# A change to a kernel

A Trainium2 kernel in Tile. Each change is traced through the code before it is run; then its result is given, and at the end why.

## The inputs

From the reference program:

~~~python
D_MODEL = 1024
BATCH = 1
SEQ = 256
DEPTH = 2
GRID_W = 64
MEM_LEN = 256
HEAD_DIM = 64
DA_HEADS = 4
DA_VDIM = 2 * HEAD_DIM
DA_QK = DA_HEADS * 2 * HEAD_DIM
DA_V = DA_HEADS * DA_VDIM
Q_BLOCK = 128
NA_HEADS = 8
NA_W = NA_HEADS * HEAD_DIM
NA_WIN_ROWS = 8
NA_WIN_COLS = 16
NA_QCOLS = 16
NA_KCOLS = 32
SC_W = 512
SC_K = 3
N_BRANCH = 3
BRANCH_W = 512
IN_SPLITS = (DA_QK, DA_QK, DA_V, NA_W, NA_W, NA_W, SC_W, SC_W, SC_W, N_BRANCH * D_MODEL)
IN_COLS = 7680
XA_HEADS = 4
XA_DIM = D_MODEL // XA_HEADS
D_FF = 2816
FFN_K = 3
ROPE_THETA = 10000.0
LN_EPS = 1e-5
D_MIX = D_MODEL
POOL_WIDTH = D_MIX // 4
POOL_WINDOWS = (2, 4, 8, 16)
POOL_GROUP = POOL_WIDTH // len(POOL_WINDOWS)
MOBA_WIDTH = D_MIX // 4
MOBA_HEADS = MOBA_WIDTH // HEAD_DIM
MOBA_BLOCK = 256
MOBA_TOPK = 3
MOBA_QCHUNK = 32
DIL_WIDTH = D_MIX // 4
DIL_HEADS = DIL_WIDTH // HEAD_DIM
DILATIONS = ((128, 1), (512, 4), (2048, 16))
CONV_WIDTH = D_MIX - POOL_WIDTH - MOBA_WIDTH - DIL_WIDTH
CONV_KERNEL = 31
def setup_inputs(seed=0):
    out = dict(first_inputs(seed))
    for name, value in second_inputs(seed + 1).items():
        if name != "x":
            out[name + "_2"] = value
    return out
def setup_inputs(seed=0):
    import zlib
    import numpy as np
    out = dict(_drawn_inputs(seed))
    spreads = {}
    factors = {'lam_q1': 6.622,
     'lam_q2': 4.96,
     'lam_k2': 7.276,
     'subln_g': 24.818,
     'rpb': 38.629,
     'ffn_conv_b': 8.0,
     'conv_b_2': 6.724,
     'conv_ln_b_2': 8.0}
    for name, (base, spread) in spreads.items():
        noise = np.random.default_rng([zlib.crc32(name.encode()), seed]).standard_normal(out[name].shape)
        drawn = base * np.exp(spread * noise) if base else spread * noise
        out[name] = __import__('jax').numpy.asarray(drawn.astype(out[name].dtype))
    for name, factor in factors.items():
        out[name] = (out[name] * factor).astype(out[name].dtype)
    return out
~~~

## The kernel

This version passes the check below. Parts that the changes do not touch are left out, as marked.

~~~python
import math
from contextlib import ExitStack
import numpy as np
import concourse.bass as bass
import concourse.tile as tile
from concourse import mybir
from concourse.masks import make_identity
from concourse._compat import with_exitstack
F32 = mybir.dt.float32
F32R = mybir.dt.float32r
I32 = mybir.dt.int32
AF = mybir.ActivationFunctionType
# ... lines 13 to 17 left out
DFF = 2816
NFF = DFF // 128
# ... lines 20 to 79 left out
def pack_weights(I):
# ... lines 81 to 98 left out
    def cols(w, c0, nk=8):
        return w[:, c0:c0 + 128].reshape(nk, 128, 128).transpose(1, 0, 2)
    out = np.empty((len(ORDER), 128, 2048), np.float32)
    for i, e in enumerate(ORDER):
# ... lines 103 to 131 left out
        elif kind == "BK":
            w, _ = sel(n, l)
# ... lines 134 to 138 left out
C_FF, C_SC, C_CV, C_CB, C_PS, C_PW, N_COLS = 0, 176, 200, 324, 328, 332, 588
def pack_cols(I):
    c = np.zeros((128, N_COLS), np.float32)
    for l in range(DEPTH):
# ... lines 143 to 147 left out
        c[:, C_PS + 2 * l:C_PS + 2 * l + 2] = I["pool_scale_2"][l].reshape(2, 128).T
# ... lines 149 to 156 left out
def constants():
# ... lines 158 to 160 left out
    rope = np.stack([np.cos(ang), np.sin(ang)], 1).reshape(2, 128, 2, 32).transpose(1, 0, 2, 3)
# ... lines 162 to 166 left out
    c1 = np.concatenate([rope.reshape(128, 128), namask, np.broadcast_to(inv2, (128, 8))], 1).astype(np.float32)
    d = t[:, None] - t[None, :]
    cm = np.where(d >= 0, 0.0, NEG)
    mult = ((d >= 0) & (d <= 128)).astype(int) + ((d >= 0) & (d % 4 == 0)) + ((d >= 0) & (d % 16 == 0))
# ... lines 171 to 177 left out
    return c1, c2, c3
class Gen:
    def __init__(self, nc, tc, T, ctx):
        self.nc, self.tc, self.T, self.ctx = nc, tc, T, ctx
        P = lambda name, bufs, **k: ctx.enter_context(tc.tile_pool(name=name, bufs=bufs, **k))
        self.p_stg = P("stg", 5)
        self.p_hl = P("hl", NHL)
        self.p_one = P("one", 1)
        self.p_xT = P("xT", 1)
        self.p_ring = P("ring", 23)
        self.p_tmp = P("tmp", 8)
# ... lines 189 to 196 stand in the diff
        self.n_split = 0
        self.stg = {}
        self.hl = {}
        self.lead = 5
# ... lines 201 to 206 stand in the diff
    def tmp(self, shape, dt=F32):
        return self.p_tmp.tile(shape, dt, tag="tmp", name=self.nm("tmp"))
    def ring(self, shape, dt=F32):
        return self.p_ring.tile(shape, dt, tag="ring", name=self.nm("ring"))
    def pair(self):
        return self.ring([128, 2, 256], F32R)
    def sm(self, n):
        t = self.p_sm.tile([128, 8], F32, tag="sm", name=self.nm("sm"))
# ... lines 215 to 223 stand in the diff
        if i >= 2 * len(ORDER):
            return
        t = self.p_stg.tile([128, 1024], F32, tag="stg", name=self.nm("stg"))
        self.nc.sync.dma_start(t, self.T["wpack"][i // 2, :, (i % 2) * 1024:(i % 2) * 1024 + 1024])
        self.stg[i] = t
        self.n_dma += 1
    def split_w(self):
        i = self.n_split
        s = self.stg.pop(i)
        h = self.p_hl.tile([128, 1024], F32R, tag="wh", name=self.nm("wh"))
        l = self.p_hl.tile([128, 1024], F32R, tag="wl", name=self.nm("wl"))
        self.nc.scalar.copy(h, s)
# ... lines 236 to 239 left out
    def pump(self, upto):
        if self.floor is not None:
            upto = min(upto, self.floor + NHL - 1)
        while self.n_split <= min(upto, 2 * len(ORDER) - 1):
# ... lines 244 to 248 left out
    def take(self, key, part):
        assert ORDER[self.cur // 2] == key and self.cur % 2 == part, (ORDER[self.cur // 2], key, part)
        self.pump(self.cur + self.lead)
        r = self.hl.pop(self.cur)
        self.cur += 1
# ... lines 254 to 270 stand in the diff
    def mm3(self, out, lh, ll, rh, rl, start, stop):
        mm = self.nc.tensor.matmul
        mm(out, lh, rh, start=start, stop=False)
        mm(out, lh, rl, start=False, stop=False)
        mm(out, ll, rh, start=False, stop=stop)
    def half_A(self, key, part, out, x, nk=8):
        h, l = self.take(key, part)
        for s in range(8 // nk):
            for k in range(nk):
                c = (s * nk + k) * 128
                xp = x(k)
                self.mm3(out[:, s, :] if nk < 8 else out, h[:, c:c + 128], l[:, c:c + 128], xp[:, 0, :], xp[:, 1, :],
                         k == 0, k == nk - 1)
    def chunk_A(self, key, x, step=True, pool=None):
        ps = (pool or self.acc)()
        p3 = ps.rearrange("p (a b) -> p a b", a=2)
        for s in range(2):
            self.half_A(key, s, p3[:, s, :], x)
            if step:
                self.step()
        return p3
    def group_B(self, keys, x, step=True, ncol=512):
        ps = [self.acc() for _ in range(2)]
        nh = 1024 // ncol
        i, n = 0, len(keys) * 2 * nh
        for key in keys:
            for part in range(2):
                h, l = self.take(key, part)
                for kk in range(nh):
                    xp = x(i)
                    w = slice(kk * ncol, kk * ncol + ncol)
                    for t in range(2):
                        ts = slice(t * 128, t * 128 + 128)
                        o = ps[t][:, :ncol]
                        mm = self.nc.tensor.matmul
                        mm(o, xp[:, 0, ts], h[:, w], start=(i == 0), stop=False)
                        mm(o, xp[:, 0, ts], l[:, w], start=False, stop=False)
                        mm(o, xp[:, 1, ts], h[:, w], start=False, stop=(i == n - 1))
                    i += 1
                if step is True or step == (key[-1], part):
                    self.step()
        return ps
    def group_Bt(self, keys, x, between):
        ps = [self.acc() for _ in range(2)]
# ... lines 315 to 321 left out
        for t in range(2):
            ts = slice(t * 128, t * 128 + 128)
# ... lines 324 to 332 left out
    def run_BK(self, keys, x, after_t0, mid=None):
        b = [[self.acc() for _ in range(2)] for _ in range(2)]
        n = 2 * len(keys)
        held = []
        mm = self.nc.tensor.matmul
        def one(t, c, h, l, i):
            xp = x(i)
            ts = slice(t * 128, t * 128 + 128)
# ... lines 341 to 365 left out
    def split_to(self, dst_h, dst_l, src, scale=None):
        nc = self.nc
        if scale is None:
            nc.scalar.copy(dst_h, src)
            nc.vector.tensor_sub(dst_l, src, dst_h.bitcast(F32))
        else:
            nc.scalar.activation(dst_h, src, AF.Copy, scale=scale)
            nc.vector.scalar_tensor_tensor(dst_l, src, scale, dst_h.bitcast(F32), op0=ALU.mult, op1=ALU.subtract)
# ... lines 374 to 380 left out
    def rstd(self, v, eps, scale=1.0):
# ... lines 382 to 384 left out
        nc.vector.tensor_scalar(a, v, scale, eps, op0=ALU.mult, op1=ALU.add)
# ... lines 386 to 390 left out
    def ln_chain(self, xs, sums, g, b):
        nc = self.nc
        nm, ns, ss, a = self.sm(1), self.sm(1), self.sm(2), self.sm(1)
# ... lines 394 to 416 left out
    def transpose_in(self, t, halves, xT):
        nc = self.nc
        for c in range(2):
            p = self.tp()
            for j in range(4):
                nc.tensor.transpose(p[:, j * 128:j * 128 + 128], halves[c][:, j * 128:j * 128 + 128], self.ident)
            p3 = p.rearrange("p (a b) -> p a b", a=4)
            ts = slice(t * 128, t * 128 + 128)
            self.split_to(xT[:, 4 * c:4 * c + 4, 0, ts], xT[:, 4 * c:4 * c + 4, 1, ts], p3)
    def new_xT(self):
        return self.p_xT.tile([128, 8, 2, 256], F32R, tag="xT", name=self.nm("xT"))
# ... lines 428 to 444 left out
    def comb_ln(self, v, ps, s):
        self.nc.vector.scalar_tensor_tensor(v, v, ALPHA, ps, op0=ALU.mult, op1=ALU.add, accum_out=s)
# ... lines 447 to 449 left out
    def rms_end(self, keys, x, scale, gap, final=False):
        nc = self.nc
        g = self.bcast_rows(gap, D)
        def comb(v, ps, s=None):
            nc.vector.scalar_tensor_tensor(v, ps, scale, v, op0=ALU.mult, op1=ALU.add)
# ... lines 455 to 461 left out
                nc.sync.dma_start(self.T["out"][0, t * 128:t * 128 + 128, c * 512:c * 512 + 512], out[c])
        finish(1, self.run_BK(keys, x, lambda banks: finish(0, banks)))
        return None, None
# ... lines 465 to 471 stand in the diff
                yield
                continue
# ... lines 474 to 499 stand in the diff
                nc.vector.reciprocal(rd, d["den"])
# ... lines 501 to 506 stand in the diff
                if d["nk"][0] == 256:
                    nc.scalar.copy(PT, d["tp"])
                else:
                    nc.scalar.copy(PT[:, 0], d["tp"][:, 0])
                    nc.scalar.copy(PT[:, 1, 1], d["tp"][:, 1, 1])
                d["PT"] = PT
            if line[1]:
                d = line[1]
                nk = d["nk"]
                sc3 = d["sc"].rearrange("p (a b) -> p a b", a=2)
                mx, nmx, den = self.sm(2), self.sm(2), self.sm(2)
                Pt = self.tmp([128, 2, 256])
# ... lines 519 to 521 left out
                else:
                    src = Pt
                    for m in range(2):
                        nc.vector.tensor_tensor_reduce(out=Pt[:, m, :nk[m]], in0=sc3[:, m, :nk[m]], in1=d["bias"](m), op0=ALU.add,
                                                       op1=ALU.max, scale=1.0, scalar=-3e38, accum_out=mx[:, m:m + 1])
                nc.vector.tensor_scalar(nmx, mx, -1.0, None, op0=ALU.mult)
                for m in range(2):
# ... lines 529 to 534 stand in the diff
    def norm_plain(self, Pt, rd, nk):
        for m in range(2):
            self.nc.vector.tensor_scalar(Pt[:, m, :nk[m]], Pt[:, m, :nk[m]], rd[:, m:m + 1], None, op0=ALU.mult)
        return Pt
    def heads_unit(self, qT, kT, v, i, bias, nk, dst, vc, done=None):
        nc = self.nc
        r = slice(64 * i, 64 * i + 64)
        def A(sc):
            for t in range(2):
                nc.tensor.matmul(sc[:, t, :nk[t]], qT[r, t * 128:t * 128 + 128], kT[r, :nk[t]], start=True, stop=True)
        def C(PT, o):
            full = nk[0] == 256
            vs = slice(vc + 64 * i, vc + 64 * i + 64)
            nc.tensor.matmul(o[r, :256], v[0][:, vs], PT[:, 0, :, :].rearrange("p a b -> p (a b)"), start=True, stop=False)
            if full:
                nc.tensor.matmul(o[r, :256], v[1][:, vs], PT[:, 1, :, :].rearrange("p a b -> p (a b)"), start=False, stop=True)
            else:
                nc.tensor.matmul(o[r, 128:256], v[1][:, vs], PT[:, 1, 1, :], start=False, stop=True)
        def post(o):
            self.split_to(dst[r, 0, :], dst[r, 1, :], o[r, :256])
            if done:
                done()
        return dict(A=A, C=C, post=post, nk=nk, bias=bias, norm=self.norm_plain)
    def setup(self):
# ... lines 559 to 561 left out
        self.ident = one.tile([128, 128], F32, name="ident")
        self.mhalf = one.tile([128, 8], F32, name="mhalf")
        self.cols = one.tile([128, N_COLS], F32, name="cols")
# ... lines 565 to 567 left out
        self.c1 = one.tile([128, 200], F32, name="c1")
    def first(self, ctx):
# ... lines 570 to 574 left out
        mraw = [self.ring([128, 2, 256]) for _ in range(4)]
# ... lines 576 to 583 left out
        for _ in range(3):
# ... lines 585 to 637 left out
    def small_setup2(self):
# ... lines 639 to 651 left out
        parts.append(rest)
        M = 12582912.0
        r = ang
        for rnd in range(2):
# ... lines 656 to 658 left out
            nc.vector.tensor_scalar(kh, r, 1.0 / (two_pi * 4096.0), M, op0=ALU.mult, op1=ALU.add)
            nc.vector.tensor_scalar(kh, kh, M, 4096.0, op0=ALU.subtract, op1=ALU.mult)
            nc.vector.tensor_scalar(k, r, 1.0 / two_pi, None, op0=ALU.mult)
            nc.vector.tensor_sub(kl, k, kh)
            nc.vector.tensor_scalar(kl, kl, M, None, op0=ALU.add)
            nc.vector.tensor_scalar(kl, kl, M, None, op0=ALU.subtract)
            yield
            for c in parts:
                yield
                for q in (kh, kl):
                    nc.vector.scalar_tensor_tensor(r, q, -c, r, op0=ALU.mult, op1=ALU.add)
        yield
# ... lines 671 to 674 left out
        for j in range(2):
            nc.scalar.activation(self.cs2[:, :, 0, 8 * j:8 * j + 8], self.trig[:, 1], AF.Sin, bias=hp, scale=-1.0)
        nc.scalar.activation(self.cs2[:, :, 1, 0:8], r, AF.Sin, scale=-1.0)
        nc.scalar.activation(self.cs2[:, :, 1, 8:16], r, AF.Sin)
    def xk(self, l, cs, done=None):
        for c in cs:
            ps = self.chunk_A(("A", "xa_k", l, c), lambda k: self.memT[:, k, :, :])
            self.nc.scalar.copy(self.KT[:, 2 * c:2 * c + 2, :], ps)
            if done is not None:
                self.defer(1, lambda c=c: done.append(c))
    def xv(self, l, g, step=True):
        ps = self.group_B([("B", "xa_v", l, g, i) for i in range(2)], lambda k: self.memT[:, k, :, :], step)
        r = []
        for t in range(2):
            v = self.ring([128, 512])
            self.nc.scalar.copy(v, ps[t])
            r.append(v)
        return r
# ... lines 693 to 709 stand in the diff
        ps = self.group_Bt([("B", "vb", l, 0, i) for i in range(2)], x, tr1)
        vb = [self.ring([128, 512]) for _ in range(2)]
        nc.scalar.copy(vb[0], ps[0])
        nc.vector.tensor_copy(vb[1], ps[1])
        qbT, kbT = [], []
        for n, lst, scale in (("qb", qbT, 0.125), ("kb", kbT, 1.0)):
            for c in range(2):
                ps = self.chunk_A(("A", n, l, c), x)
                t = self.ring([128, 2, 256])
                nc.scalar.activation(t, ps, AF.Copy, scale=scale)
                lst.append(t)
        if l == 0:
            self.small_setup(self.lamr)
        yb = [self.pair() for _ in range(4)]
        units = []
        na_m = self.c1[:, 128:192]
        bias = {}
        def na_bias(hp):
            if hp not in bias:
                b = pna.tile([128, 2, 384], F32, tag="nab", name=self.nm("nab"))
                nc.gpsimd.dma_start(b, T["rpb"][l, hp])
                b4 = b.rearrange("p h (r c) -> p (h r) c", c=64)
                nc.gpsimd.tensor_tensor(b4, b4, na_m[:, None, :].to_broadcast([128, 12, 64]), op=ALU.add)
# ... lines 733 to 736 left out
        for hp in range(4):
            for i in range(2):
                units.append(self.heads_unit(qbT[hp // 2][:, hp % 2, :], kbT[hp // 2][:, hp % 2, :], vb, i, na(hp, i),
                                             [256, 256], yb[hp], 128 * hp))
        qkaT = [[], []]
# ... lines 742 to 748 stand in the diff
            def A(sc):
                q, k = qkaT[0][h // 2], qkaT[1][h // 2]
                for t in range(2):
                    nc.tensor.matmul(sc[:, t, :], q[r, h % 2, t * 128:t * 128 + 128], k[r, h % 2, :], start=True, stop=True)
            def norm(Pt, rd, nk):
                if m == 0:
                    first[h] = self.norm_plain(Pt, rd, nk)
                    return None
                r2 = self.sm(2)
                nc.vector.tensor_scalar(r2, rd, self.lam[:, l:l + 1], -1.0, op0=ALU.mult, op1=ALU.mult)
                w = first[h]
                for t in range(2):
                    nc.vector.scalar_tensor_tensor(w[:, t, :], Pt[:, t, :], r2[:, t:t + 1], w[:, t, :], op0=ALU.mult, op1=ALU.add)
                return w
            def C(PT, o):
                for t in range(2):
                    for c in range(2):
                        nc.tensor.matmul(o[:, t * 128:t * 128 + 128], PT[:, c, t, :], va[c][:, h * 128:h * 128 + 128],
                                         start=(c == 0), stop=(c == 1))
            def post(o):
                y = self.tmp([128, 2, 128])
                ya_nat[h] = y
                nc.scalar.copy(y, o[:, :256].rearrange("p (a b) -> p a b", a=2))
                ss = self.sm(2)
                for t in range(2):
                    sq = self.tmp([128, 128])
                    nc.scalar.activation(sq, y[:, t, :], AF.Square, accum_out=ss[:, t:t + 1])
                rr = self.rstd(ss, LN_EPS, 1.0 / 128)
                for t in range(2):
                    nc.vector.scalar_tensor_tensor(y[:, t, :], y[:, t, :], rr[:, t:t + 1], self.subg[:, l, :], op0=ALU.mult, op1=ALU.mult)
            def post2():
# ... lines 780 to 791 stand in the diff
                units.append(diff_unit(h, m))
        side = self.attend(units)
        self.sides.append(side)
# ... lines 795 to 815 stand in the diff
        nc.vector.tensor_copy(va[1], ps[1])
        yc = []
        for c in range(2):
            ps = self.chunk_A(("A", "gc", l, c), x)
            gc = self.tmp([128, 2, 256])
            nc.scalar.copy(gc, ps)
            ps = self.chunk_A(("A", "hc", l, c), x)
            nc.vector.tensor_tensor(gc, ps, gc, op=ALU.mult)
            y = self.tmp([128, 2, 256])
            for s in range(2):
                w = lambda j: self.cols[:, C_SC + 12 * l + 3 * (2 * c + s) + j:C_SC + 12 * l + 3 * (2 * c + s) + j + 1]
                nc.scalar.activation(y[:, s, :], gc[:, s, :], AF.Copy, scale=w(1))
                nc.vector.scalar_tensor_tensor(y[:, s, 1:], gc[:, s, :255], w(0), y[:, s, 1:], op0=ALU.mult, op1=ALU.add)
                nc.vector.scalar_tensor_tensor(y[:, s, :255], gc[:, s, 1:], w(2), y[:, s, :255], op0=ALU.mult, op1=ALU.add)
            ps = self.chunk_A(("A", "gb", l, c), x)
            nc.vector.tensor_tensor(y, ps, y, op=ALU.mult)
            for s in range(2):
# ... lines 833 to 842 stand in the diff
                for j in range(2):
                    ps = self.chunk_A(("A", "gate%d" % i, l, 2 * c + j), x)
                    g = self.tmp([128, 2, 256])
                    nc.scalar.activation(g, ps, AF.Sigmoid)
# ... lines 847 to 853 stand in the diff
                        macc[m] = self.ring([128, 2, 256])
                        nc.vector.tensor_tensor(macc[m], ps, gs[j], op=ALU.mult)
                    else:
                        nc.vector.tensor_tensor(gs[j], ps, gs[j], op=ALU.mult)
                        nc.vector.tensor_tensor(macc[m], macc[m], gs[j], op=ALU.add)
                    if i == 0:
                        for s in range(2):
                            p = self.pair()
                            self.split_to(p[:, 0, :], p[:, 1, :], macc[m][:, s, :])
                            merged.append(p)
        return self.ln_end([("BK", "mix_out", l, k) for k in range(4)], lambda i: merged[i], T["ln_g"][l, 0], T["ln_b"][l, 0])
    def cross(self, l, xT, tr1):
# ... lines 866 to 870 left out
        def unit(h):
            def A(sc):
                for t in range(2):
                    for f in range(2):
                        nc.tensor.matmul(sc[:, t, :], qT[h][:, f, t * 128:t * 128 + 128], KT[:, 2 * h + f, :], start=(f == 0),
                                         stop=(f == 1))
            def C(PT, o):
                o3 = o.rearrange("p (a b) -> p a b", a=2)
                for f in range(2):
                    vc = (h % 2) * 256 + f * 128
                    for c in range(2):
                        nc.tensor.matmul(o3[:, f, :], V[h // 2][c][:, vc:vc + 128], PT[:, c, :, :].rearrange("p a b -> p (a b)"),
                                         start=(c == 0), stop=(c == 1))
            def post(o):
                o3 = o.rearrange("p (a b) -> p a b", a=2)
                for f in range(2):
                    p = self.pair()
                    self.split_to(p[:, 0, :], p[:, 1, :], o3[:, f, :])
                    oT.append(p)
            return dict(A=A, C=C, post=post, nk=[256, 256], bias=None, norm=self.norm_plain,
                        ready=lambda: len(qT) > h and len(kok) > h, ready_c=lambda: len(vok) > h // 2)
        side = self.attend([unit(h) for h in range(4)])
        self.sides.append(side)
# ... lines 894 to 918 left out
        def get(i):
            while len(oT) <= i:
                self.step()
            return oT[i]
        return self.ln_end([("BK", "xa_o", l, k) for k in range(4)], get, T["ln_g"][l, 1], T["ln_b"][l, 1])
    def ffn1(self, l, xT, tr1):
# ... lines 925 to 927 left out
        def gated(j, g, u):
            a, s, p = self.tmp([128, 256]), self.tmp([128, 256]), self.pair()
            c = C_FF + 88 * l + 4 * j
            w = [self.cols[:, c + i:c + i + 1] for i in range(4)]
            nc.scalar.activation(a, g, AF.Identity, bias=w[3], scale=w[1])
            nc.vector.scalar_tensor_tensor(a[:, 1:], g[:, :255], w[0], a[:, 1:], op0=ALU.mult, op1=ALU.add)
            nc.vector.scalar_tensor_tensor(a[:, :255], g[:, 1:], w[2], a[:, :255], op0=ALU.mult, op1=ALU.add)
            def rest():
                nc.scalar.activation(s, a, AF.Silu)
                nc.vector.tensor_tensor(a, u, s, op=ALU.mult)
                self.split_to(p[:, 0, :], p[:, 1, :], a)
            self.defer(1, rest)
            hT.append(p)
        ps = self.group_Bt([("B", "ffu", l, 0, i) for i in range(2)], x, tr1)
        uT = [self.ring([128, 2, 256]) for _ in range(2)]
        def u_in(t):
            nat = self.tmp([128, 512])
            nc.scalar.copy(nat, ps[t])
            p = self.tp()
            for j in range(4):
                nc.tensor.transpose(p[:, j * 128:j * 128 + 128], nat[:, j * 128:j * 128 + 128], self.ident)
            p3 = p.rearrange("p (a b) -> p a b", a=4)
            for j in range(2):
                nc.scalar.copy(uT[j][:, :, t * 128:t * 128 + 128], p3[:, 2 * j:2 * j + 2, :])
        for c in range(2):
            g = self.chunk_A(("A", "ffg", l, c), x)
            if c == 0:
                for t in range(2):
                    u_in(t)
# ... lines 957 to 963 stand in the diff
            return self.ln_end(keys, lambda i: hT[i], T["ln_g"][l, 2], T["ln_b"][l, 2])
        g, b = self.bcast_rows(T["ln_g"][l, 2], D), self.bcast_rows(T["ln_b"][l, 2], D)
        rg = self.bcast_rows(T["ffn1_norm_2"][0], D)
        return self.norm_end(keys, lambda i: hT[i], self.comb_ln,
                             lambda t, sums: self.rms_chain(self.ln_chain(self.halves(t), sums, g, b), rg))
    def second(self, ctx, xT, tr1):
        nc, T = self.nc, self.T
        p2 = ctx.enter_context(self.tc.tile_pool(name="second", bufs=1))
# ... lines 972 to 975 left out
        self.cacc = [p2.tile([128, 256], F32, name="cacc%d" % c) for c in range(2)]
# ... lines 977 to 986 left out
    def swiglu(self, l, which, xT, tr1, gap, final=False):
# ... lines 988 to 992 left out
        nat = []
        for t in range(2):
            s = self.tmp([128, 256])
            nc.scalar.activation(s, pb[t][:, 256:], AF.Silu)
            nc.vector.tensor_tensor(s, pb[t][:, :256], s, op=ALU.mult)
            nat.append(s)
        def first():
            p = self.tp().rearrange("p (a b) -> p a b", a=2)
            for t in range(2):
                for j in range(2):
                    nc.tensor.transpose(p[:, j, t * 128:t * 128 + 128], nat[t][:, j * 128:j * 128 + 128], self.ident)
            for j in range(2):
# ... lines 1005 to 1011 stand in the diff
            nc.scalar.activation(s, ps[:, 1, :], AF.Silu)
            nc.vector.tensor_tensor(s, ps[:, 0, :], s, op=ALU.mult)
            self.split_to(p[:, 0, :], p[:, 1, :], s)
            hT.append(p)
        return self.rms_end([("BK", n + "_o", l, k) for k in range(NFF // 2)], lambda i: hT[i], 0.5, gap, final=final)
    def rope_part(self, ps, t):
        nc = self.nc
        x = self.tmp([128, 512])
        nc.scalar.copy(x, ps)
        x3 = x.rearrange("p (h d) -> p h d", h=8)
        a, b = self.tmp([128, 8, 16]), self.tmp([128, 8, 16])
        cb = self.cs2[:, t, 0, None, :].to_broadcast([128, 8, 16])
        nc.vector.tensor_tensor(a, x3[:, :, 0:16], cb, op=ALU.mult)
        nc.vector.tensor_tensor(b[:, :, 0:8], x3[:, :, 8:16], self.cs2[:, t, 1, None, 0:8].to_broadcast([128, 8, 8]), op=ALU.mult)
        nc.vector.tensor_tensor(b[:, :, 8:16], x3[:, :, 0:8], self.cs2[:, t, 1, None, 8:16].to_broadcast([128, 8, 8]), op=ALU.mult)
        nc.vector.tensor_tensor(x3[:, :, 0:16], a, b, op=ALU.add)
        return x
    def qk2(self, n, l, x, tr1=None):
        nc = self.nc
        keys = [("B", n, l, 0, i) for i in range(2)]
        ps = self.group_Bt(keys, x, tr1) if tr1 else self.group_B(keys, x)
        q, k = self.ring([128, 2, 256]), self.ring([128, 2, 256])
        nat = [self.rope_part(ps[t], t) for t in range(2)]
        done = []
        def turn(t):
            p = self.tp()
            for j in range(4):
# ... lines 1039 to 1047 stand in the diff
    def conv_side(self, l, mix, done):
        nc = self.nc
        n = 0
        for j in range(31):
            for c in range(2):
                w = self.cols[:, C_CV + 62 * l + 31 * c + j:C_CV + 62 * l + 31 * c + j + 1]
                v = self.hpad[c][:, j:j + 256]
                if j == 0:
                    nc.vector.tensor_scalar(self.cacc[c], v, w, self.cols[:, C_CB + 2 * l + c:C_CB + 2 * l + c + 1],
                                            op0=ALU.mult, op1=ALU.add)
                else:
                    nc.vector.scalar_tensor_tensor(self.cacc[c], v, w, self.cacc[c], op0=ALU.mult, op1=ALU.add)
                n += 1
                if n % 5 == 0:
# ... lines 1062 to 1071 stand in the diff
            nc.vector.bn_aggr(mv, st)
            r = self.rstd(mv[:, 1:2], LN_EPS)
# ... lines 1074 to 1090 stand in the diff
        nc, T = self.nc, self.T
        x = lambda k: xT[:, k, :, :]
        mix = [self.pair() for _ in range(8)]
        done = set()
# ... lines 1095 to 1097 left out
        def units(q, k, cst, vc, m0, ready):
            nk = [128, 256]
            us = [self.heads_unit(q[:, hp, :], k[:, hp, :], v, i, lambda t: self.c2[:, cst, t, :nk[t]], nk, mix[m0 + hp],
                                  vc + 128 * hp, (lambda m=m0 + hp: done.add(m)) if i else None)
# ... lines 1102 to 1105 left out
        side = self.attend(units(qd, kd, 1, 256, 4, rdy_d) + units(qm, km, 0, 0, 2, rdy_m))
        self.sides.append(side)
        for c in range(2):
            ps = self.chunk_A(("UG", "cv", l, c), x)
            s = self.tmp([128, 256])
            nc.scalar.activation(s, ps[:, 1, :], AF.Sigmoid)
            nc.vector.tensor_tensor(self.hpad[c][:, 30:286], ps[:, 0, :], s, op=ALU.mult)
        conv = self.conv_side(l, mix, done)
        self.sides.append(conv)
        vps = self.group_B([("B", "vmd", l, 0, i) for i in range(2)], x)
        for t in range(2):
            v.append(self.ring([128, 512]))
            nc.scalar.copy(v[t], vps[t])
        self.defer(1, lambda: vok.append(1))
        ps = self.group_B([("P", "pl", l)], x, ncol=256)
        up = self.tmp([128, 2, 256])
        for t in range(2):
            nc.scalar.copy(up[:, t, :], ps[t][:, :256])
        pT = self.tmp([128, 2, 256])
        def pool1():
            po = self.tp().rearrange("p (a b) -> p a b", a=2)
            for g in range(4):
# ... lines 1128 to 1144 stand in the diff
        def get(i):
            m = 2 * ks[i // 2] + i % 2
            while m not in done:
                self.step()
            return mix[m]
# ... lines 1150 to 1152 left out
def build(ctx, tc, T):
    nc = tc.nc
    with tc.manual_schedule():
        g = Gen(nc, tc, T, ctx)
        g.setup()
        with ExitStack() as c1:
            xT, tr1 = g.first(c1)
        with ExitStack() as c2:
            g.second(c2, xT, tr1)
def arrays_of(inputs):
    I = {k: np.asarray(v) for k, v in inputs.items()}
    c1, c2, c3 = constants()
    a = {
# ... lines 1166 to 1168 left out
        "cols": pack_cols(I),
# ... lines 1170 to 1173 left out
        "c1": c1, "c2": c2, "c3": c3,
# ... lines 1175 to 1189 left out
~~~

## The check

Each version is built for the chip and then run in the instruction-level simulator with its race detector on. The run must end, and the outputs must be finite and agree with the reference within bounds. A version can fail by a data race, a semaphore race, a deadlock, NaN or inf, wrong values, a read of memory that it has not written, or a refusal by the build. The simulator fills memory that was never written with NaN and refuses most reads of bytes that still belong to an earlier tile. Tile gives a tile its slot at its first write; tiles of one tag take their slots in the order in which the code first writes them, while other ready work may be reordered; a deadlock over slots is found when the kernel is built.

## Change 1, to the kernel above

~~~diff
--- before.py
+++ after.py
@@ -189,8 +189,8 @@
         self.p_sm = P("sm", 24)
         PS = bass.MemoryType.PSUM
         self.p_acc = P("acc", 4, space=PS)
-        self.p_sc = P("sc", 2, space=PS)
-        self.p_tp = P("tp", 2, space=PS)
+        self.p_tp = P("tp", 4, space=PS)
+        self.used = 0
         self.n = 0
         self.cur = 0
         self.n_dma = 0
@@ -201,6 +201,7 @@
         self.floor = None
         self.sides = []
         self.later = []
+        self.early = []
     def nm(self, s):
         self.n += 1
         return "%s_%d" % (s, self.n)
@@ -215,9 +216,8 @@
         return t[:, :n]
     def acc(self):
         return self.p_acc.tile([128, 512], F32, tag="acc", name=self.nm("acc"))
-    def sc(self):
-        return self.p_sc.tile([128, 512], F32, tag="sc", name=self.nm("sc"))
     def tp(self):
+        self.used += 1
         return self.p_tp.tile([128, 512], F32, tag="tp", name=self.nm("tp"))
     def dma_w(self):
         i = self.n_dma
@@ -254,17 +254,23 @@
         return r
     def defer(self, n, fn):
         self.later.append([n, fn])
+    def first_next(self, fn):
+        self.early.append(fn)
     def step(self):
-        for d in list(self.later):
-            d[0] -= 1
-            if d[0] <= 0:
-                self.later.remove(d)
-                d[1]()
+        self.used = 0
+        early, self.early = self.early, []
+        for f in early:
+            f()
         for s in list(self.sides):
             try:
                 next(s)
             except StopIteration:
                 self.sides.remove(s)
+        for d in list(self.later):
+            d[0] -= 1
+            if d[0] <= 0 and self.used < 4:
+                self.later.remove(d)
+                d[1]()
     def drain(self, s):
         while s in self.sides:
             self.step()
@@ -465,7 +471,7 @@
     def attend(self, units):
         nc = self.nc
         todo = list(units)
-        line = [None] * 8
+        line = [None] * 9
         yes = lambda: True
         while True:
             if line[4] and not line[4].get("ready_c", yes)():
@@ -474,26 +480,10 @@
             u = None
             if todo and todo[0].get("ready", yes)():
                 u = dict(todo.pop(0))
-            line = [u] + line[:7]
+            line = [u] + line[:8]
             if not todo and not any(line):
                 return
             tail = lambda i: line[i] if line[i] and not line[i].get("half") else None
-            if line[0]:
-                d = line[0]
-                d["sc"] = self.sc()
-                d["A"](d["sc"].rearrange("p (a b) -> p a b", a=2))
-            if tail(3):
-                d = tail(3)
-                p = self.tp()
-                p4 = p.rearrange("p (c m q) -> p c m q", m=2, c=2)
-                for m in range(2):
-                    for c in range(d["nk"][m] // 128):
-                        nc.tensor.transpose(p4[:, c, m, :], d["P"][:, m, c * 128:c * 128 + 128], self.ident)
-                d["tp"] = p4
-            if tail(5):
-                d = tail(5)
-                d["o"] = self.sc()
-                d["C"](d["PT"], d["o"])
             if line[2]:
                 d = line[2]
                 rd = self.sm(2)
@@ -501,6 +491,8 @@
                 d["P"] = d["norm"](d["Pt"], rd, d["nk"])
             if tail(6):
                 tail(6)["post"](tail(6)["o"])
+            if line[8] and "post3" in line[8]:
+                line[8]["post3"]()
             if tail(4):
                 d = tail(4)
                 PT = self.tmp([128, 2, 2, 128])
@@ -529,6 +521,22 @@
                     nc.scalar.activation(Pt[:, m, :nk[m]], src[:, m, :nk[m]], AF.Exp, bias=nmx[:, m:m + 1], scale=1.0,
                                          accum_out=den[:, m:m + 1])
                 d["Pt"], d["den"] = Pt, den
+            if tail(3):
+                d = tail(3)
+                p = self.tp()
+                p4 = p.rearrange("p (c m q) -> p c m q", m=2, c=2)
+                for m in range(2):
+                    for c in range(d["nk"][m] // 128):
+                        nc.tensor.transpose(p4[:, c, m, :], d["P"][:, m, c * 128:c * 128 + 128], self.ident)
+                d["tp"] = p4
+            if tail(5):
+                d = tail(5)
+                d["o"] = self.tp()
+                d["C"](d["PT"], d["o"])
+            if line[0]:
+                d = line[0]
+                d["sc"] = self.tp()
+                d["A"](d["sc"].rearrange("p (a b) -> p a b", a=2))
             if line[7] and "post2" in line[7]:
                 line[7]["post2"]()
             yield
@@ -693,17 +701,15 @@
     def rope_full(self, ps, t):
         nc = self.nc
         p4 = ps.rearrange("p (m h d) -> p m h d", m=8, h=2)
-        cos = self.c1[:, t * 64:t * 64 + 32]
-        sin = self.c1[:, t * 64 + 32:t * 64 + 64]
-        a, b = self.tmp([128, 8, 2, 32]), self.tmp([128, 8, 2, 32])
-        sb = sin[:, None, :].to_broadcast([128, 8, 32])
-        cb = cos[:, None, :].to_broadcast([128, 8, 32])
-        for h in range(2):
+        cb = self.c1[:, t * 64:t * 64 + 32][:, None, :].to_broadcast([128, 8, 32])
+        sb = self.c1[:, t * 64 + 32:t * 64 + 64][:, None, :].to_broadcast([128, 8, 32])
+        a = self.tmp([128, 8, 2, 32])
+        def piece(h):
+            b = self.tmp([128, 8, 32])
             nc.vector.tensor_tensor(a[:, :, h, :], p4[:, :, h, :], cb, op=ALU.mult)
-            nc.vector.tensor_tensor(b[:, :, h, :], p4[:, :, 1 - h, :], sb, op=ALU.mult)
-        nc.vector.tensor_tensor(a[:, :, 0, :], a[:, :, 0, :], b[:, :, 0, :], op=ALU.subtract)
-        nc.vector.tensor_tensor(a[:, :, 1, :], a[:, :, 1, :], b[:, :, 1, :], op=ALU.add)
-        return a.rearrange("p m h d -> p (m h d)")
+            nc.vector.tensor_tensor(b, p4[:, :, 1 - h, :], sb, op=ALU.mult)
+            nc.vector.tensor_tensor(a[:, :, h, :], a[:, :, h, :], b, op=ALU.add if h else ALU.subtract)
+        return a.rearrange("p m h d -> p (m h d)"), piece
     def mixer1(self, l, xT, tr1, pna):
         nc, T = self.nc, self.T
         x = lambda k: xT[:, k, :, :]
@@ -742,7 +748,7 @@
         turned = []
         va = []
         ya_nat = {}
-        ya = [self.pair() for _ in range(4)]
+        ya = []
         first = {}
         def diff_unit(h, m):
             r = slice(64 * m, 64 * m + 64)
@@ -780,12 +786,17 @@
                 p = self.tp()
                 for t in range(2):
                     nc.tensor.transpose(p[:, t * 128:t * 128 + 128], ya_nat[h][:, t, :], self.ident)
-                self.split_to(ya[h][:, 0, :], ya[h][:, 1, :], p[:, :256])
+                ya_nat[h] = p
+            def post3():
+                p = ya_nat[h]
+                y = self.pair()
+                self.split_to(y[:, 0, :], y[:, 1, :], p[:, :256])
+                ya.append(y)
             u = dict(A=A, nk=[256, 256], bias=None, norm=norm, ready=lambda: len(turned) == 4)
             if m == 0:
                 u["half"] = True
             else:
-                u.update(C=C, post=post, post2=post2)
+                u.update(C=C, post=post, post2=post2, post3=post3)
             return u
         for h in range(4):
             for m in range(2):
@@ -795,21 +806,22 @@
         for i, n in enumerate(("qa", "ka")):
             ps = self.group_B([("B", n, l, 0, j) for j in range(2)], x)
             qkaT[i].extend(self.ring([128, 2, 256]) for _ in range(2))
-            nat = [None, None]
-            def rope(t, nat=nat, ps=ps):
-                nat[t] = self.rope_full(ps[t], t)
+            nat = [self.rope_full(ps[t], t) for t in range(2)]
             def turn(t, i=i, nat=nat):
                 p = self.tp()
                 for j in range(4):
-                    nc.tensor.transpose(p[:, j * 128:j * 128 + 128], nat[t][:, j * 128:j * 128 + 128], self.ident)
+                    nc.tensor.transpose(p[:, j * 128:j * 128 + 128], nat[t][0][:, j * 128:j * 128 + 128], self.ident)
                 p3 = p.rearrange("p (a b) -> p a b", a=4)
-                for j in range(2):
-                    nc.scalar.activation(qkaT[i][j][:, :, t * 128:t * 128 + 128], p3[:, 2 * j:2 * j + 2, :], AF.Copy,
-                                         scale=0.125 if i == 0 else 1.0)
-                turned.append(t)
+                def out():
+                    for j in range(2):
+                        nc.scalar.activation(qkaT[i][j][:, :, t * 128:t * 128 + 128], p3[:, 2 * j:2 * j + 2, :], AF.Copy,
+                                             scale=0.125 if i == 0 else 1.0)
+                    turned.append(t)
+                self.first_next(out)
             for t in range(2):
-                self.defer(1 + t, lambda t=t, rope=rope: rope(t))
-                self.defer(3 + t, lambda t=t, turn=turn: turn(t))
+                for h in range(2):
+                    self.defer(1 + 2 * t + h, lambda f=nat[t][1], h=h: f(h))
+                self.defer(4 + 2 * t, lambda t=t, turn=turn: turn(t))
         ps = self.group_B([("B", "va", l, 0, i) for i in range(2)], x)
         va.extend(self.ring([128, 512]) for _ in range(2))
         nc.scalar.copy(va[0], ps[0])
@@ -833,10 +845,13 @@
                 p = self.pair()
                 self.split_to(p[:, 0, :], p[:, 1, :], y[:, s, :])
                 yc.append(p)
-        self.drain(side)
+        def ya_k(k):
+            while len(ya) <= k:
+                self.step()
+            return ya[k]
         macc = [None] * 4
         merged = []
-        ys = {0: ya, 1: yb, 2: yc}
+        ys = {0: ya_k, 1: lambda k: yb[k], 2: lambda k: yc[k]}
         for i in (2, 1, 0):
             for c in range(2):
                 gs = []
@@ -847,7 +862,7 @@
                     gs.append(g)
                 for j in range(2):
                     ps = self.acc().rearrange("p (a b) -> p a b", a=2)
-                    self.half_A(("A4", "br%d" % i, l, c), j, ps, lambda k: ys[i][k], nk=4)
+                    self.half_A(("A4", "br%d" % i, l, c), j, ps, ys[i], nk=4)
                     self.step()
                     m = 2 * c + j
                     if i == 2:
@@ -957,7 +972,7 @@
             for s in range(2):
                 gated(2 * c + s, g[:, s, :], uT[c][:, s, :])
         for j in range(4, NFF):
-            ps = self.chunk_A(("UG", "ffn", l, j), x, pool=self.acc if j < NFF - 2 else self.sc)
+            ps = self.chunk_A(("UG", "ffn", l, j), x, pool=self.acc if j < NFF - 2 else self.tp)
             gated(j, ps[:, 1, :], ps[:, 0, :])
         keys = [("BK", "ffn_o", l, k) for k in range(NFF // 2)]
         if l + 1 < DEPTH:
@@ -1005,7 +1020,7 @@
                 hT.append(self.pair())
                 self.split_to(hT[j][:, 0, :], hT[j][:, 1, :], p[:, j, :])
         for j in range(2, NFF):
-            ps = self.chunk_A(("UG", n, l, j), x, pool=self.acc if j < NFF - 2 else self.sc)
+            ps = self.chunk_A(("UG", n, l, j), x, pool=self.acc if j < NFF - 2 else self.tp)
             if j == 2:
                 first()
             s, p = self.tmp([128, 256]), self.pair()
@@ -1039,9 +1054,11 @@
                 nc.tensor.transpose(p[:, j * 128:j * 128 + 128], nat[t][:, j * 128:j * 128 + 128], self.ident)
             p3 = p.rearrange("p (a b) -> p a b", a=4)
             ts = slice(t * 128, t * 128 + 128)
-            nc.scalar.activation(q[:, :, ts], p3[:, 0:2, :], AF.Copy, scale=0.125)
-            nc.vector.tensor_copy(k[:, :, ts], p3[:, 2:4, :])
-            done.append(t)
+            def out():
+                nc.scalar.activation(q[:, :, ts], p3[:, 0:2, :], AF.Copy, scale=0.125)
+                nc.scalar.copy(k[:, :, ts], p3[:, 2:4, :])
+                done.append(t)
+            self.first_next(out)
         self.defer(2, lambda: turn(0))
         self.defer(3, lambda: turn(1))
         return q, k, lambda: len(done) == 2
@@ -1062,10 +1079,7 @@
                     yield
         yield
         y2 = []
-        for t in range(2):
-            p = self.tp()
-            for c in range(2):
-                nc.tensor.transpose(p[:, c * 128:c * 128 + 128], self.cacc[c][:, t * 128:t * 128 + 128], self.ident)
+        def norm(t, p):
             st = self.p_sm.tile([128, 6], F32, tag="st", name=self.nm("st"))
             nc.vector.bn_stats(st, p[:, :256])
             mv = self.sm(2)
@@ -1074,17 +1088,32 @@
             y = self.tmp([128, 256])
             nc.vector.scalar_tensor_tensor(y, p[:, :256], mv[:, 0:1], self.cln[:, l, 0, :], op0=ALU.subtract, op1=ALU.mult)
             nc.vector.scalar_tensor_tensor(y, y, r, self.cln[:, l, 1, :], op0=ALU.mult, op1=ALU.add)
-            y2.append(y)
+            return y
+        ps = []
+        for t in range(2):
+            while self.used >= 3:
+                yield
+            p = self.tp()
+            for c in range(2):
+                nc.tensor.transpose(p[:, c * 128:c * 128 + 128], self.cacc[c][:, t * 128:t * 128 + 128], self.ident)
+            ps.append(p)
+            self.first_next(lambda t=t, p=p: y2.append(norm(t, p)))
+            yield
+        yield
+        while self.used >= 3:
             yield
         p = self.tp()
         p3 = p.rearrange("p (a b) -> p a b", a=2)
         for t in range(2):
             for c in range(2):
                 nc.tensor.transpose(p3[:, c, t * 128:t * 128 + 128], y2[t][:, c * 128:c * 128 + 128], self.ident)
-        s = self.tmp([128, 2, 256])
-        nc.scalar.activation(s, p3, AF.Silu)
-        for c in range(2):
-            self.split_to(mix[6 + c][:, 0, :], mix[6 + c][:, 1, :], s[:, c, :])
+        def fin():
+            s = self.tmp([128, 2, 256])
+            nc.scalar.activation(s, p3, AF.Silu)
+            for c in range(2):
+                self.split_to(mix[6 + c][:, 0, :], mix[6 + c][:, 1, :], s[:, c, :])
+        self.first_next(fin)
+        yield
         done.update((6, 7))
         yield
     def mixer2(self, l, xT, tr1):
@@ -1128,17 +1157,19 @@
                 r = slice(64 * (g % 2), 64 * (g % 2) + 64)
                 nc.tensor.matmul(po[r, g // 2, :], up[:, 0, 64 * g:64 * g + 64], self.band[:, 0, g, :], start=True, stop=False)
                 nc.tensor.matmul(po[r, g // 2, 128:], up[:, 1, 64 * g:64 * g + 64], self.band[:, 1, g, 128:], start=False, stop=True)
-            nc.scalar.copy(pT, po)
+            self.first_next(lambda: nc.scalar.copy(pT, po))
         def pool2():
             pm = self.tp().rearrange("p (a b) -> p a b", a=2)
             pw = self.cols[:, C_PW + 128 * l:C_PW + 128 * l + 128].rearrange("p (a b) -> p a b", a=2)
             for g in range(4):
                 r = slice(64 * (g % 2), 64 * (g % 2) + 64)
                 nc.tensor.matmul(pm[r, g // 2, :], pw[r, g // 2, :], pT[r, g // 2, :], start=True, stop=True)
-            for c in range(2):
-                self.split_to(mix[c][:, 0, :], mix[c][:, 1, :], pm[:, c, :],
-                              scale=self.cols[:, C_PS + 2 * l + c:C_PS + 2 * l + c + 1])
-            done.update((0, 1))
+            def out():
+                for c in range(2):
+                    self.split_to(mix[c][:, 0, :], mix[c][:, 1, :], pm[:, c, :],
+                                  scale=self.cols[:, C_PS + 2 * l + c:C_PS + 2 * l + c + 1])
+                done.update((0, 1))
+            self.first_next(out)
         self.defer(1, pool1)
         self.defer(2, pool2)
         ks = W_OUT
~~~

### Trace

1. Hunks in order.
- Pools: `sc` (2 banks) goes and `tp` grows from 2 to 4. `self.used` and `self.early` are new.
- `tp()` counts `used`. `step()` now runs early functions, then sides, then deferred ones under `self.used < 4`.
- `attend`: nine stages. PE work (transposes, C, A) moves below the PSUM readers, and all of it uses `tp`. A `post3` stage is added.
- `rope_full` becomes `a` plus `piece(h)`, with tag `tmp`.
- `mixer1`: `ya` is filled lazily, `post2` is split into `post2` and `post3`, and rope and turn are deferred as 1, 2, 3, 4 and 4, 6. `drain(side)` becomes `ya_k`.
- `ffn1` and `swiglu`: the last two chunks use `tp`.
- `qk2`, `conv_side`, `pool1`, `pool2`: readers move to `first_next`. The k copy goes to ScalarE.

2. PSUM space: acc 4 + tp 4 = 8 banks of 2 KiB, which is exactly what the Trainium skill's PSUM page gives per partition. The shown uses of `sc()` are all replaced.

3. Line length: `[u] + line[:8]` gives indices 0..8, so `line[8]` is legal from the first trip.

4. Can a step of `attend` need a fifth `tp` slot? A step writes at most transposes (stage 3), `o` (stage 5), `sc` (stage 0) and the `post2` tile (stage 7). The next step reads `o` in `post`, the `post2` tile in `post3`, the transposes in `nc.scalar.copy(PT, ...)` and `sc` in stage 1. All four reads are above that step's first `self.tp()`, so four slots suffice.

5. Other users in the same step. Heads units have no `post2`, so they use at most 3. `conv_side` yields while `self.used >= 3`, leaving at most 3 after the sides. One deferred function then makes 4. Their readers are early functions, run before the next step's sides. The count closes.

6. What if `attend` stalls on `ready_c`? The stalled line holds `sc` of stage 0 and the transposes of stage 3, and `used` is reset to 0 each step, so the counter does not see them. In `mixer2` the stall can last through the vmd steps, until `vok` is set by a deferred function. The convolution needs 62 operations, a yield every 5, so its first `tp` comes about 14 steps after the first vmd step. `pool1` is deferred after the pl group. The shown turns fall in the cv steps or before them, and each takes one slot released next step. Two held plus one or two is within four. In `cross` only four units exist: at the first stall stage 0 is empty and no transpose tile is held. Some lines there are left out.

7. Rope data. `piece(0)` forms p0·cos − p1·sin, and `piece(1)` forms p1·cos + p0·sin, as before. Each takes one PSUM input and one SBUF input, legal for VectorE. The list order is t0h0, t0h1, turn0, t1h0, t1h1, turn1, so each turn follows both its pieces.

8. Can the gate delay a piece? Attend steps 1–4 fall in qa and 5–8 in ka. At step 8, stage 0 holds u7, stage 3 u4 and stage 5 u2, so `used` is 3. qa's turn0 (count 4) runs and makes it 4, so t1h1 (count 4) waits for step 9, after va's part 0. The acc slots are then qa[0], qa[1], ka[0], ka[1], and va[1] needs qa[1]'s slot, still to be read by that piece.

9. Does that close a cycle? PE halts at va[1]. VectorE must reach t1h1 past step 9's norm, `post` and stage 1. Their inputs (`sc` of u7, `o` of u2, earlier exponentials) come from PE work before va. The piece also needs a `tmp` slot for `b`. Before PE moves, the live tiles are three Pt, two PT and qa's second `a`: six. `b` is the seventh of 8. ScalarE's early `out` reads turn0's tile, written before va. VectorE therefore reaches the piece and releases the bank. The old `attend` likewise wrote A into the two-slot `sc` above the code that read the previous tile, so a first write ahead of the older tile's reader is accepted by this builder where that reader waits on nothing later on PE. No cycle appears.

10. Later trips: at va step 4 (attend 12), diff units have not begun, so stage 0 and stage 3 are empty and `used` is 1. ka's turn0 delays nothing. va's pieces are finished before gc takes ka's banks.

11. Is `yb` written before branch 1 reads it, with the drain gone? u7 enters at step 8 and posts at step 14. Branch 1 follows 12 + 12 + 12 = 36 steps. Diff units enter about step 15, `post3` runs at 24, 26, 28, 30, and `ya_k` loops until `len(ya) > k`. `va` is filled after step 12, while the first diff C is near step 21. Written first in each case.

12. Ring slots: branch 2 may overlap `post3`. yb 4 + yc 4 + qkaT 4 + va 2 + ya 4 + macc 4 = 22 of 23. The FFN's 22 `hT` pairs already leave only one slot beyond them, which suggests no long-lived residual occupies this tag. `merged` appears after all of `ya` exists.

13. `tmp` in the diff phase: `first[h]`, one or two Pt, PT, `y` and `sq` come to about five or six, plus gc and `y` of the short convolution. That is within 8, and the transient `sq` and Pt are released by ScalarE, VectorE or PE work already issued.

14. Could `pool2` read `pT` before its copy? Both would run in one step only if `pool1` were delayed. Step 5 gives `used` ≤ 3 after the sides, so `pool1` runs at its first step. Its copy runs early in the next, above `pool2`, and `pool2`'s `out` sets `done` itself.

15. `conv_side`: norm(0) runs early one step later, norm(1) the step after. The added `yield` keeps `y2` complete before the final transposes. `fin` runs early before `done.update((6, 7))`. `turned` and `done.append` sit inside their readers too.

16. FFN tails: chunks 20 and 21 hold two `tp` banks until `rest`, or the immediate reads in `swiglu`. Each `step` resets `used`, so nothing starves. `run_BK`'s body is left out.

17. Weighing: the riskiest access is va[1]'s first write over qa[1] ahead of the delayed rope piece. It closes because the piece waits on nothing later on PE. No shown line gives a lost wait, a stale read or a full tag. The remaining doubt lies in the omitted lines and in slot deadlock; the forecast is a pass.

Verdict before the run: it passes the check (chance of passing: 77 in 100).

### Result

The version passed the check.

## Why change 1 passed

A near version deadlocked:

~~~text
DeadlockException: Deadlock detected!
Tile tp_226_1162 (needed by I-1163, InstMatmult from kernel.py::802) is waiting for a slot of tag 'tp' of pool 'tp' (bufs=2); all of that tag's slots are held by tp_215_1119, tp_216_1124.
Tile stg_246_1214 (needed by I-1215, InstDMACopy from kernel.py::227) is waiting for a slot of tag 'stg' of pool 'stg' (bufs=5); all of that tag's slots are held by stg_169_954, stg_186_1002, stg_198_1047, stg_212_1098, stg_225_1148.
If the tiles on a line above must be live at the same time, raise bufs= for their tag or give some of them another tag.
  line 1188, in kernel: with tile.TileContext(nc) as tc:
~~~

From that version to this one (the hunks that bear on the fault; 13 others are left out):

~~~diff
--- before.py
+++ after.py
@@ -190,6 +190,6 @@
         PS = bass.MemoryType.PSUM
         self.p_acc = P("acc", 4, space=PS)
-        self.p_sc = P("sc", 2, space=PS)
-        self.p_tp = P("tp", 2, space=PS)
+        self.p_tp = P("tp", 4, space=PS)
+        self.used = 0
         self.n = 0
         self.cur = 0
@@ -216,7 +217,6 @@
     def acc(self):
         return self.p_acc.tile([128, 512], F32, tag="acc", name=self.nm("acc"))
-    def sc(self):
-        return self.p_sc.tile([128, 512], F32, tag="sc", name=self.nm("sc"))
     def tp(self):
+        self.used += 1
         return self.p_tp.tile([128, 512], F32, tag="tp", name=self.nm("tp"))
     def dma_w(self):
@@ -255,10 +255,11 @@
     def defer(self, n, fn):
         self.later.append([n, fn])
+    def first_next(self, fn):
+        self.early.append(fn)
     def step(self):
-        for d in list(self.later):
-            d[0] -= 1
-            if d[0] <= 0:
-                self.later.remove(d)
-                d[1]()
+        self.used = 0
+        early, self.early = self.early, []
+        for f in early:
+            f()
         for s in list(self.sides):
             try:
@@ -266,4 +267,9 @@
             except StopIteration:
                 self.sides.remove(s)
+        for d in list(self.later):
+            d[0] -= 1
+            if d[0] <= 0 and self.used < 4:
+                self.later.remove(d)
+                d[1]()
     def drain(self, s):
         while s in self.sides:
@@ -475,24 +481,8 @@
             if todo and todo[0].get("ready", yes)():
                 u = dict(todo.pop(0))
-            line = [u] + line[:7]
+            line = [u] + line[:8]
             if not todo and not any(line):
                 return
             tail = lambda i: line[i] if line[i] and not line[i].get("half") else None
-            if line[0]:
-                d = line[0]
-                d["sc"] = self.sc()
-                d["A"](d["sc"].rearrange("p (a b) -> p a b", a=2))
-            if tail(3):
-                d = tail(3)
-                p = self.tp()
-                p4 = p.rearrange("p (c m q) -> p c m q", m=2, c=2)
-                for m in range(2):
-                    for c in range(d["nk"][m] // 128):
-                        nc.tensor.transpose(p4[:, c, m, :], d["P"][:, m, c * 128:c * 128 + 128], self.ident)
-                d["tp"] = p4
-            if tail(5):
-                d = tail(5)
-                d["o"] = self.tp()
-                d["C"](d["PT"], d["o"])
             if line[2]:
                 d = line[2]
@@ -530,4 +522,20 @@
                                          accum_out=den[:, m:m + 1])
                 d["Pt"], d["den"] = Pt, den
+            if tail(3):
+                d = tail(3)
+                p = self.tp()
+                p4 = p.rearrange("p (c m q) -> p c m q", m=2, c=2)
+                for m in range(2):
+                    for c in range(d["nk"][m] // 128):
+                        nc.tensor.transpose(p4[:, c, m, :], d["P"][:, m, c * 128:c * 128 + 128], self.ident)
+                d["tp"] = p4
+            if tail(5):
+                d = tail(5)
+                d["o"] = self.tp()
+                d["C"](d["PT"], d["o"])
+            if line[0]:
+                d = line[0]
+                d["sc"] = self.tp()
+                d["A"](d["sc"].rearrange("p (a b) -> p a b", a=2))
             if line[7] and "post2" in line[7]:
                 line[7]["post2"]()
@@ -802,8 +813,10 @@
                     nc.tensor.transpose(p[:, j * 128:j * 128 + 128], nat[t][0][:, j * 128:j * 128 + 128], self.ident)
                 p3 = p.rearrange("p (a b) -> p a b", a=4)
-                for j in range(2):
-                    nc.scalar.activation(qkaT[i][j][:, :, t * 128:t * 128 + 128], p3[:, 2 * j:2 * j + 2, :], AF.Copy,
-                                         scale=0.125 if i == 0 else 1.0)
-                turned.append(t)
+                def out():
+                    for j in range(2):
+                        nc.scalar.activation(qkaT[i][j][:, :, t * 128:t * 128 + 128], p3[:, 2 * j:2 * j + 2, :], AF.Copy,
+                                             scale=0.125 if i == 0 else 1.0)
+                    turned.append(t)
+                self.first_next(out)
             for t in range(2):
                 for h in range(2):
~~~

The easiest place to break is `turn`, which takes a `tp` tile while `attend` still holds unread ones.

In the near version `step` ran deferred functions before the sides, and `attend` took two `tp` tiles per step for heads units: the stage 3 transposes and `d["o"] = self.tp()`. With `bufs=2`, the message has tp_226_1162 waiting at I-1163, `turn`'s transpose, behind tp_215_1119 and tp_216_1124. Those are likely those two tiles; the message does not name them. `turn` then queued its `nc.scalar.activation` at once. The releasing reads, `nc.scalar.copy(PT, ...)` and the ScalarE part of `post`, stood behind it. The kernel is built under `tc.manual_schedule()`, which keeps ScalarE's instructions in the order written, so the cycle closes: the activation needs the transpose, the transpose needs a slot, and the slot needs the later copy. The stg line is likely a consequence, since weight splits also use ScalarE.

The passing version puts the reads above the PE block in `attend`, runs the sides before the deferred functions, gives `tp` four slots, gates on `if d[0] <= 0 and self.used < 4:`, and moves `turn`'s read to `self.first_next(out)`. Every tile counted in a step is then read in the next step before a new one is taken, unless `attend` stalls. The deciding rule comes from the message and the written order that `tc.manual_schedule()` keeps.

On a chip. No chip run of this version is shown, and a pass in the simulator leaves that open.

The trace in hindsight. The forecast was right. Steps 4 and 5 decided it: at most four tiles per step, read above the next step's first `self.tp()`, with deferred users gated. They count slots but do not name the ScalarE cycle that the near run shows.

Step 10 is false in "va's pieces are finished before gc takes ka's banks": va has no pieces; they are ka's, the last running at attend step 12. Step 15 wrongly credits the added `yield` with keeping `y2` complete: the `yield` inside the loop already does that, because norm(1) runs as an early function above the sides of the next step, before `conv_side` resumes.

Step 13's "about five or six" is an estimate and omits branch 2's two gate tiles, which can overlap the diff units. Steps 6, 12 and 16 rest partly on left-out lines. The pass settles the doubts over `tmp`, `ring` and the stall for this build. Recounted, steps 8, 9 and 11 hold: the delayed piece, the six live `tmp` tiles and the 36 steps.

To carry over. When several users share one PSUM tag, check that no reader of a new tile is queued on an in-order engine ahead of the reads that must free its slot, and count the tiles unread at each step.
